# A change to a kernel

A Trainium2 kernel in raw Bass. Each change is traced through the code before it is run; then its result is given, and at the end why.

## The inputs

From the reference program:

~~~python
D_MODEL = 1024
BATCH = 1
SEQ = 2048
DEPTH = 1
MLA_HEADS = 8
MLA_Q_RANK = 256
MLA_KV_RANK = 128
MLA_NOPE_DIM = 64
MLA_ROPE_DIM = 32
MLA_QK_DIM = MLA_NOPE_DIM + MLA_ROPE_DIM
MLA_V_DIM = 64
MLA_WIDTH = MLA_HEADS * MLA_V_DIM
DSA_HEADS = 8
DSA_KV_HEADS = 2
DSA_HEAD_DIM = 64
DSA_WIDTH = DSA_HEADS * DSA_HEAD_DIM
DSA_ROT_DIM = DSA_HEAD_DIM // 4
IDX_HEADS = 8
IDX_DIM = 32
IDX_ROT_DIM = IDX_DIM // 4
INDEX_TOPK_MAX = 256
ROPE_THETA = 500000.0
Q_BLOCK = 128
NORM_EPS = 1e-6
IN_SPLITS = (
    MLA_Q_RANK, MLA_KV_RANK, MLA_ROPE_DIM, MLA_WIDTH,
    DSA_HEADS * DSA_HEAD_DIM, DSA_KV_HEADS * DSA_HEAD_DIM,
    DSA_KV_HEADS * DSA_HEAD_DIM, DSA_WIDTH,
    IDX_HEADS * IDX_DIM, IDX_DIM, IDX_HEADS,
    D_MODEL, D_MODEL,
)
D_IN = sum(IN_SPLITS)
N_MIXERS = 4
EPS = 1e-6
NEG = -1e30
BIG = 1e30
T5_BUCKETS = 32
T5_MAX_DIST = 128
ATTN_HEADS = 16
HEAD_DIM = D_MODEL // ATTN_HEADS
KV_HEADS = 4
GQA = ATTN_HEADS // KV_HEADS
SWA_WINDOW = 128
RWKV_HEAD = 64
def setup_inputs(seed=0):
    out = dict(first_inputs(seed))
    for name, value in second_inputs(seed + 1).items():
        if name != "x":
            out[name + "_2"] = value
    return out
def setup_inputs(seed=0):
    import zlib
    import numpy as np
    out = dict(_drawn_inputs(seed))
    spreads = {}
    factors = {'norm_gain': 8.0,
     'b_merge': 8.0,
     'mla_q_norm': 8.0,
     'mla_kv_norm': 8.0,
     'mla_q_gain': 8.0,
     'mla_k_gain': 8.0,
     'dsa_q_gain': 8.0,
     'dsa_k_gain': 8.0,
     'norm_g_2': 5.798,
     'a_sinks_2': 64.0}
    for name, (base, spread) in spreads.items():
        noise = np.random.default_rng([zlib.crc32(name.encode()), seed]).standard_normal(out[name].shape)
        drawn = base * np.exp(spread * noise) if base else spread * noise
        out[name] = __import__('jax').numpy.asarray(drawn.astype(out[name].dtype))
    for name, factor in factors.items():
        out[name] = (out[name] * factor).astype(out[name].dtype)
    return out
~~~

## The kernel

This version passes the check below. Parts that the changes do not touch are left out, as marked.

~~~python
import math
from contextlib import ExitStack
import numpy as np
import concourse.bass as bass
from concourse import mybir
from concourse.alu_op_type import AluOpType as ALU
F32 = mybir.dt.float32
F32R = mybir.dt.float32r
BF16 = mybir.dt.bfloat16
I32 = mybir.dt.int32
ACT = mybir.ActivationFunctionType
AX = mybir.AxisListType
P = 128
T = 2048
# ... lines 15 to 17 left out
GT = 512
NG = T // GT
EPS = 1e-6
H = 8
QK, NOPE, ROPE_M = 96, 64, 32
# ... lines 23 to 32 left out
WH, WKV, WG = 16, 4, 4
# ... lines 34 to 36 left out
class Sems:
    def __init__(self, nc):
        self.nc, self.live = nc, []
    def __call__(self, name, count=None):
        if count is None:
            self.live.append(self.nc.alloc_semaphore(name=name))
            return self.live[-1]
        return [self(f"{name}{i}") for i in range(count)]
    def end_stage(self):
        self.nc.clear_and_free_semaphores(self.live)
        self.nc.all_engine_barrier()
        self.live = []
# ... lines 49 to 91 left out
def stage_front(nc, sem, ident, a, h_dram, qkT, qbT, kbT, qiT, kiT, va, vb, wi, bias, mla):
# ... lines 93 to 95 left out
    place = lambda t, b: 6 * t + BLOCKS.index(b)
    S = 4
    stores_of = lambda z: 96 if BLOCKS[z % 6] == 5 else 32
    stored_until = lambda z: sum(stores_of(y) for y in range(z % S, z, S))
    with ExitStack() as c:
# ... lines 101 to 159 left out
        t_stored = sem("b_t_stored", S)
# ... lines 161 to 167 left out
        def free(eng, use):
            eng.wait_ge(released[ring[use] % 3], ring[use] // 3 + 1)
        def is_turned(eng, use):
            eng.wait_ge(turned, ring[use] + 1)
# ... lines 172 to 184 left out
        def _(sp):
# ... lines 186 to 230 left out
            for n in range(n_slots + 1):
                i, s = divmod(n, 12)
                if n == 12 * NT + 1:
                    sp.wait_ge(projected, 3 * NT)
                    for z in range(6 * 4 - S, 6 * 4):
                        sp.wait_ge(t_stored[z % S], stored_until(z) + stores_of(z))
# ... lines 237 to 247 left out
            for z in range(6 * NT - S, 6 * NT):
                sp.wait_ge(t_stored[z % S], stored_until(z) + stores_of(z))
            sp.wait_ge(v_stored, 32 * NT)
        @block.scalar
        def _(act):
# ... lines 253 to 294 left out
            def turn(use):
# ... lines 296 to 313 left out
                else:
                    z = place(t, j)
                    if z >= S:
                        act.wait_ge(t_stored[z % S], stored_until(z))
# ... lines 318 to 399 left out
        def _(dve):
# ... lines 401 to 410 left out
            def turn(use):
# ... lines 412 to 426 left out
                else:
                    z = place(t, j)
                    dve.wait_ge(t_hi, z + 1)
                    for r0, x0, x1 in turned_parts(j):
                        last = nc.vector.tensor_tensor(tl[0:r0, z % S, x0:x1], src[0:r0, x0:x1],
                                                       th[0:r0, z % S, x0:x1].bitcast(F32), ALU.subtract)
                    last.then_inc(done, 1)
            def evacuate(t, x):
                p = p_p[:, (3 * t + x) % 2]
                if x == 0:
                    dve.wait_ge(c_squared, 2 * t + 2)
                    for y, n in enumerate((256, 128)):
# ... lines 439 to 468 left out
            def norms(t):
# ... lines 470 to 476 left out
                if t == NT - 1:
                    dve.wait_ge(const_in, 16 * 5)
                    dve.drain()
                    for n, (h0, h1) in enumerate(((0, H), (H, H + KV))):
# ... lines 481 to 488 left out
            for n, (rd, f0) in enumerate(FREQS):
# ... lines 490 to 540 left out
        def _(pool):
# ... lines 542 to 579 left out
            def store_h(t):
                for half in range(2):
                    free(pool, ("X", t, half))
# ... lines 583 to 585 left out
            def spread_k(t):
                pool.wait_ge(c_kept, t + 1)
                if t >= 2:
                    is_turned(pool, ("B", t - 2, 3))
# ... lines 590 to 600 left out
            def gains(t):
# ... lines 602 to 608 left out
                for n, (h0, h1) in enumerate(((0, H), (H, H + KV)) if t < NT - 1 else ()):
# ... lines 610 to 635 left out
        def _(pe):
            def turn(use):
                kind, t, j = use
                r = ring[use]
                if kind == "X":
                    pe.wait_ge(x_normed, t + 1)
                    blocks = [(P, xt[:, t % 2, (4 * j + x) * P:(4 * j + x + 1) * P]) for x in range(4)]
                elif kind == "C":
                    pe.wait_ge(c_kept, t + 1)
                    blocks = [(P, cc[:, x * P:(x + 1) * P]) for x in range(3)]
                elif j < 4:
                    pe.wait_ge(roped, t + 1)
                    blocks = [(P, qk[:, t % 2, QK * (4 * j + x):QK * (4 * j + x) + P]) for x in range(4)]
                else:
# ... lines 650 to 652 left out
                    blocks = [(P, x[:, y * P:(y + 1) * P]) for y in range(4)] if j == 4 else [
# ... lines 654 to 656 left out
                for x, (r0, src) in enumerate(blocks):
                    last = nc.tensor.transpose(p_t[0:r0, r % 3, x * P:(x + 1) * P], src, ident[:])
                last.then_inc(turned, 1)
            def project(t, x, part):
                use, w = 3 * t + x, PARTS[x][1]
                if part == 0:
                    if x == 0:
                        free(pe, ("X", t, 0))
                        free(pe, ("X", t, 1))
                    if use >= 2:
                        read = use - 2
                        if read % 3 == 0:
                            pe.wait_ge(c_squared, 2 * (read // 3) + 2)
                        elif read % 3 == 1:
                            pe.wait_ge(v_lo, 3 * (read // 3) + 1)
                        else:
                            pe.wait_ge(p_kept, 2 * (read // 3) + 2)
# ... lines 674 to 680 left out
            def up_project(t, u):
                use = 4 * t + u
                if u == 0:
                    free(pe, ("C", t, 0))
# ... lines 685 to 688 left out
                if use >= 3:
                    tile, read = divmod(use - 3, 4)
                    if read < 2:
                        pe.wait_ge(q_up, 4 * tile + read + 1)
                    else:
                        pe.wait_ge(v_lo, 3 * tile + read)
# ... lines 695 to 709 left out
                if i < NT:
                    project(i, s // 4, s % 4)
                if n == 9:
                    bias.tensor(pe)
                if front_up(n) is not None:
                    up_project(*front_up(n))
                if front_turn(n) is not None:
                    turn(front_turn(n))
# ... lines 718 to 730 stand in the diff
    def act_start(self, act): ...
    def pool_start(self, pool): ...
    def wait_bias(self, dve, n, s): ...
    def place_probs(self, space, r):
        return space(f"{self.tag}_probs{r}", [P, self.rooms[r]])
    def sync_unit(self, sp, n): ...
    def sync_end(self, sp): ...
    rooms = (4 * T, 4 * T)
def probs_places(units, rooms):
    at, covers, live = [], [], []
    r, c = 0, 0
    for n, u in enumerate(units):
        at.append([])
        covers.append([])
        for s, keys in enumerate(u["keys"]):
            if c + keys > rooms[r]:
                r, c = (r + 1) % len(rooms), 0
            under = [x for x in live if x[0] == r and x[1] < c + keys and c < x[2]]
            live = [x for x in live if x not in under] + [(r, c, c + keys, n, s)]
            at[n].append((r, c))
            covers[n].append(max((x[3:] for x in under), default=None))
            c += keys
    return at, covers
def last_place(unit, s):
    return max(place for place, (j, s0) in enumerate(unit["blocks"]) if s0 <= s)
def exp_pieces(unit, s, width):
    keys = unit["keys"][s]
    if keys <= width:
# ... lines 759 to 813 stand in the diff
    n_halved = [sum(halved(m) for m in range(n)) for n in range(len(units) + 1)]
    piece = {step[1:4]: x for x, step in enumerate(step for step in steps if step[0] == "S")}
    last_piece = lambda n, s: -(-units[n]["keys"][s] // GT) - 1
    n_b = [sum(len(u["blocks"]) for u in units[:n]) for n in range(len(units) + 1)]
    A = layer.score_banks
    B = 6 - A
    ring = lambda n, place: (n_b[n] + n + place) % B
    n_sub = lambda n, s: 4 * n + s
    with ExitStack() as c:
        sb = lambda n, s, d=F32: space(f"{tag}_{n}", s, d)
        rooms = [layer.place_probs(space, r) for r in range(len(layer.rooms))]
        maxes = sb("maxes", [P, R, 4, 4])
        shift = sb("shift", [P, R, 4])
        th = sb("th", [P, S, GT], F32R)
        tl = sb("tl", [P, S, GT], F32R)
        sums = sb("sums", [P, R, 2, 4])
        inv = sb("inv", [P, 2, 4])
        spread = sb("spread", [P, 2, GT])
        halves = sb("halves", [P, 2, GT])
        lower = sb("lower", [HD, GT])
        ot = sb("ot", [HD, 2, GT])
        p_s = c.enter_context(nc.psum_tensor(f"{tag}_p_s", [P, A, GT], F32))
        p_t = c.enter_context(nc.psum_tensor(f"{tag}_p_t", [P, B, GT], F32))
        p_o = c.enter_context(nc.psum_tensor(f"{tag}_p_o", [P, 2, GT], F32))
        scored, moved, shifted, exped, turned, hi_done, lo_done, multiplied, inverted, inv_turned, spread_done, weighed, out_done = (
            sem(f"{tag}_{n}") for n in ("scored", "moved", "shifted", "exped", "turned", "hi_done",
                                        "lo_done", "multiplied", "inverted", "inv_turned", "spread_done",
                                        "weighed", "out_done"))
        stored, lowered, totaled = sem(f"{tag}_stored", 2), sem(f"{tag}_lowered"), sem(f"{tag}_totaled")
        n_s = [sum(-(-k // GT) for u in units[:n] for k in u["keys"]) for n in range(len(units) + 1)]
        output_read = weighed if layer.packed else out_done
        layer.setup(nc, sem, space, dict(exped=exped, inverted=inverted, multiplied=multiplied, moved=moved,
                                            lo_done=lo_done, n_b=n_b, n_s=n_s, stored=stored))
        block = c.enter_context(nc.Block())
        def probs(n, s, k0, w):
            r, c0 = places[n][s]
            return rooms[r][:, c0 + k0:c0 + k0 + w]
        @block.sync
        def _(sp):
            ahead = layer.ahead
            for n in range(ahead):
                layer.load(sp, n)
            for n in range(len(units)):
                if n + ahead < len(units):
                    layer.load(sp, n + ahead)
                if n >= 1:
                    sp.wait_ge(out_done, n)
                    sp.dma_start(layer.store(n - 1), ot[:, (n - 1) % 2]).then_inc(stored[(n - 1) % 2], 16)
                layer.sync_unit(sp, n)
            n = len(units) - 1
            sp.wait_ge(out_done, n + 1)
            sp.dma_start(layer.store(n), ot[:, n % 2]).then_inc(stored[n % 2], 16)
            for p in range(2):
                sp.wait_ge(stored[p], 16 * len(range(p, len(units), 2)))
            layer.sync_end(sp)
        @block.tensor
        def _(pe):
            layer.pe_start(pe)
            i = 0
            behind = []
            def multiply():
                n, place, j, s0 = behind.pop(0)
                b = n_b[n] + place
                if place == 0:
                    layer.wait_values(pe, n)
# ... lines 879 to 881 left out
                out = p_o[:, n % 2, s0 * P:GT]
                v, last = layer.values(n, j), place == len(units[n]["blocks"]) - 1
                hi, lo = th[:, b % S, s0 * P:GT], tl[:, b % S, s0 * P:GT]
                if layer.packed:
# ... lines 886 to 894 left out
            def wait_bank(n, place):
                r = n_b[n] + n + place - B
                if r < 0:
                    return
                m = max(x for x in range(n + 1) if n_b[x] + x <= r)
                if r - n_b[m] - m == len(units[m]["blocks"]):
# ... lines 901 to 903 left out
            for step in steps:
                if step[0] == "S":
                    _, n, s, ch, k0, w, last = step
                    if s == 0 and ch == 0:
                        layer.wait_scores(pe, n)
                    if i >= A:
                        pe.wait_ge(moved, i - A + 1)
                    layer.scores(p_s[:, i % A, 0:w], n, s, k0, w).then_inc(scored, 1)
                    i += 1
                elif step[0] == "B":
                    _, n, place, j, s0 = step
# ... lines 915 to 917 left out
                    for s in range(s0, 4):
                        last = nc.tensor.transpose(p_t[:, ring(n, place), s * P:(s + 1) * P],
                                                   probs(n, s, j * P, P), ident[:])
                    last.then_inc(turned, 1)
                    behind.append((n, place, j, s0))
                    if len(behind) > layer.lag:
                        multiply()
                elif step[0] == "V":
                    n = step[1]
                    place = len(units[n]["blocks"])
# ... lines 928 to 933 left out
            while behind:
                multiply()
        @block.vector
        def _(dve):
            layer.dve_start(dve)
            i = 0
            for step in steps:
                if step[0] == "S":
                    _, n, s, ch, k0, w, last = step
                    if ch == 0:
                        layer.wait_bias(dve, n, s)
                        if covers[n][s]:
                            m, x = covers[n][s]
                            dve.wait_ge(turned, n_b[m] + last_place(units[m], x) + 1)
                        if n >= R:
                            dve.wait_ge(shifted, n_sub(n - R, s) + 1)
                    so_far = -3e38
                    if ch >= 2:
                        dve.wait_ge(moved, piece[n, s, ch - 2] + 1)
                        so_far = maxes[:, n % R, s, ch - 2:ch - 1]
                    dve.wait_ge(scored, i + 1)
                    nc.vector.tensor_tensor_reduce(
                        out=probs(n, s, k0, w), in0=p_s[:, i % A, 0:w],
                        in1=layer.bias(n, s, k0, w), scale=1.0, scalar=so_far,
                        op0=ALU.add, op1=ALU.max, accum_out=maxes[:, n % R, s, ch:ch + 1]).then_inc(moved, 1)
                    i += 1
                elif step[0] == "B":
                    _, n, place, j, s0 = step
                    b = n_b[n] + place
                    if b >= S:
                        dve.wait_ge(multiplied, b - S + 1)
                    dve.wait_ge(hi_done, b + 1)
                    nc.vector.tensor_tensor(tl[:, b % S, s0 * P:GT], p_t[:, ring(n, place), s0 * P:GT],
                                            th[:, b % S, s0 * P:GT].bitcast(F32),
                                            ALU.subtract).then_inc(lo_done, 1)
                    if place == 0:
# ... lines 970 to 975 left out
                        nc.vector.reciprocal(inv[:, n % 2], sums[:, n % R, 0]).then_inc(inverted, 1)
                elif step[0] == "O":
                    n = step[1]
                    dve.wait_ge(multiplied, n_b[n + 1])
                    dve.wait_ge(spread_done, n + 1)
                    if not layer.packed:
# ... lines 982 to 991 left out
        def _(act):
            layer.act_start(act)
            for step in steps:
                if step[0] == "E":
                    _, n, s, e = step
                    k0, w = exp_pieces(units[n], s, layer.exp_width)[e]
                    act.wait_ge(shifted, n_sub(n, s) + 1)
                    if n >= R and s == 0:
                        act.wait_ge(inverted, n - R + 1)
                    nc.scalar.activation(probs(n, s, k0, w), probs(n, s, k0, w), ACT.Exp, bias=shift[:, n % R, s:s + 1],
                                         scale=layer.scale, accum_out=sums[:, n % R, e, s:s + 1]).then_inc(exped, 1)
                elif step[0] == "B":
                    _, n, place, j, s0 = step
                    b = n_b[n] + place
                    act.wait_ge(turned, b + 1)
                    if b >= S:
                        act.wait_ge(multiplied, b - S + 1)
                    nc.scalar.activation(th[:, b % S, s0 * P:GT], p_t[:, ring(n, place), s0 * P:GT],
                                         ACT.Copy).then_inc(hi_done, 1)
                elif step[0] == "V":
# ... lines 1012 to 1015 left out
                    nc.scalar.activation(spread[:, n % 2], p_t[:, ring(n, len(units[n]["blocks"]))],
                                         ACT.Copy).then_inc(spread_done, 1)
        @block.gpsimd
        def _(pool):
            layer.pool_start(pool)
            n_shifted = n_totaled = 0
            for step in steps:
                if step[0] == "S" and step[6]:
                    _, n, s, ch = step[:4]
                    n_shifted += 1
                    m = maxes[:, n % R, s, ch:ch + 1]
                    pool.wait_ge(moved, piece[n, s, ch] + 1)
                    if n >= R:
                        pool.wait_ge(exped, n_exp[n - R, s])
                    if ch:
                        nc.gpsimd.tensor_scalar(shift[:, n % R, s:s + 1], m, maxes[:, n % R, s, ch - 1:ch],
                                                -layer.scale, ALU.max, ALU.mult).then_inc(shifted, 1)
                    else:
                        nc.gpsimd.tensor_scalar(shift[:, n % R, s:s + 1], m, -layer.scale, None,
                                                ALU.mult).then_inc(shifted, 1)
                elif step[0] == "B" and step[2] == 0 and halved(step[1]):
# ... lines 1037 to 1039 left out
                    nc.gpsimd.tensor_tensor(sums[:, n % R, 0], sums[:, n % R, 0], sums[:, n % R, 1],
                                            ALU.add).then_inc(totaled, 1)
                elif step[0] == "O" and layer.packed:
# ... lines 1043 to 1055 left out
class Mla(Attention):
    scale = QK ** -0.5
    tag = "mla"
    def __init__(self, nc, qkT, va, oT, bias_job, at, lo_odd):
        self.nc, self.qkT, self.va, self.oT, self.bias_job, self.at = nc, qkT, va, oT, bias_job, at
        self.of = [(h, NG - 1 - g if h % 2 else g) for h in range(H) for g in range(NG)]
        self.units = [dict(keys=[P * (NG * g + s + 1) for s in range(4)],
                           blocks=[(j, max(0, j - 4 * g)) for j in range(4 * g + 4)])
                      for _, g in self.of]
        pairs = {("hi", 0): at, ("hi", 1): at + 7 * H_HALF // 4, ("lo", 0): at + H_HALF, ("lo", 1): lo_odd}
        self.q, self.k = ([[nc.alloc_sbuf_tensor_at(f"mla_{x}_{half}{p}", [QK, T], F32R,
                                                    offset=pairs[half, p] + H_HALF // 8 * z) for p in range(2)]
                           for half in ("hi", "lo")] for z, x in enumerate("qk"))
        self.v = nc.alloc_sbuf_tensor_at("mla_v", [P, 2, NT, P], F32R, offset=at + H_HALF // 4)
        self.first_in = [nc.alloc_semaphore(name=f"mla_first_in{g}") for g in range(NG)]
    def place_probs(self, space, r):
        return self.nc.alloc_sbuf_tensor_at(f"mla_probs{r}", [P, 4 * T], F32,
                                            offset=self.at + (5 * r + 2) * H_HALF // 4 - r * H_HALF // 2)
    def setup(self, nc, sem, space, sems):
        sb = lambda n, s, d=F32: space(f"mla_{n}", s, d)
        self.sems = sems
        self.none = sb("none", [P, GT])
        self.causal = sb("causal", [P, GT])
        self.in_ = sem("mla_in", 2)
        self.bias_made = sem("mla_bias_made")
        self.bias_job.start_spread(sem)
    def pool_start(self, pool):
        g = self.nc.gpsimd
# ... lines 1084 to 1091 left out
    def sync_unit(self, sp, n):
        if n % NG == 2 and n // NG < self.bias_job.pieces:
# ... lines 1094 to 1096 left out
        if n == NG * (H - 1):
            sp.wait_ge(self.sems["multiplied"], self.sems["n_b"][n])
# ... lines 1099 to 1104 left out
    def load_unit(self, sp, n):
        h, g = n // NG, n % NG
        p = h % 2
        if h == 0:
            at, blocks = slice(g * GT, (g + 1) * GT), slice(4 * g, 4 * g + 4)
            done = self.first_in[g]
        elif g == 0:
            at, blocks, done = slice(0, T), slice(0, NT), self.in_[p]
        else:
            return
        if h >= 2 and g == 0:
            sp.wait_ge(self.sems["multiplied"], self.sems["n_b"][NG * (h - 1)])
# ... lines 1117 to 1119 left out
        sp.dma_start(self.v[:, p, blocks].bitcast(F32),
# ... lines 1121 to 1128 left out
    def scores(self, out, n, s, k0, w):
        p, t = n // NG % 2, self.of[n][1] * 4 + s
        q = [x[p][:, t * P:(t + 1) * P] for x in self.q]
        k = [x[p][:, k0:k0 + w] for x in self.k]
        return mm3(self.nc.tensor, out, q, k, start=True, stop=True)
    def bias(self, n, s, k0, w):
        if k0 + w == self.units[n]["keys"][s]:
# ... lines 1136 to 1146 left out
def gate_chunks():
    return [(c0 + P * j, row + P * j, func, j if biased else None)
            for c0, row, func, count, biased in ((C_GA, 0, ACT.Silu, 4, False), (C_GB, 512, ACT.Silu, 4, False),
                                                 (C_MA, 1024, ACT.Sigmoid, 16, True))
            for j in range(count)]
H_HALF = NT * KD * P * 4
PAIRED = 2
def gate_order():
    first = [(n, g) for g in range(NG) for n in range(PAIRED)]
    return first + [(n, g) for n in range(PAIRED, len(gate_chunks())) for g in range(NG)]
def index_steps(tiles, chunks):
    order = gate_order()
    total = len(order) * KD
    keys = lambda t: P * (t + 1)
    after_top = lambda t: 8 + int(5 * keys(t) / T)
    selection = lambda t: 4 + 6.5e-3 * keys(t)
    GATE = 0.68
    cost = [8.5e-3 * keys(tiles[0])] + [8.5e-3 * (keys(t) + keys(b)) + 7 for b, t in zip(tiles, tiles[1:])] + [
        8.5e-3 * keys(tiles[-1]) + 16]
    steps, given = [("W", 0), ("W", 1)], 0
    def give(count):
        nonlocal given
        for _ in range(min(count, total - given)):
            u, k = divmod(given, KD)
            steps.append(("G", u, k))
            given += 1
            chunk, g = order[u]
            if k == KD - 1:
                if (chunk, g) == (0, NG - 1):
                    steps.append(("W", 2))
                elif (chunk, g) == (2, 1):
                    steps.append(("W", 3))
                elif g == 0 and 3 <= chunk < len(gate_chunks()) - 1:
                    steps.append(("W", chunk + 1))
    passed = 0
    for n, t in enumerate(tiles + [None]):
        before, after = tiles[n - 1] if n else None, tiles[n - 2] if n >= 2 else None
        passed += cost[n]
        share = int((total - 4) * passed / sum(cost) + 0.5) - given
        marks = []
        if t is not None:
            heads = [("I", t, h, k0, width) for h in range(H) for k0, width in chunks(t)]
            begin = 0.6 * min(0.5, selection(after) / (share * GATE)) if after is not None else 0
            marks += [(begin + (1 - begin) * (x + 0.5) / len(heads), 1, step) for x, step in enumerate(heads)]
        if before is not None:
            marks += [((i + 0.5) / HALVINGS * 0.95, 0, ("H", before, i)) for i in range(HALVINGS)]
        if after is not None:
            marks.append((after_top(after) / share, 2, ("R", after)))
        done = 0
        for place, _, step in sorted(marks):
            give(int(place * share) - done)
            done = int(place * share)
            steps.append(step)
        give(share - done)
        if t is not None:
            steps.append(("M", t))
        if before is not None:
            steps.append(("T", before))
    give(total)
    steps.append(("R", tiles[-1]))
    return steps
def index_tiles():
    return list(range(NT - 1, TOPK // P - 1, -1))
class IndexInputs:
    def __init__(self, nc, space, at, qiT, kiT, wi, h_dram, w_in, b_merge):
        self.nc, self.qiT, self.kiT, self.wi, self.h_dram, self.w_in, self.b_merge = (
            nc, qiT, kiT, wi, h_dram, w_in, b_merge)
        self.hT = [nc.alloc_sbuf_tensor_at(f"i_hT_{n}", [P, NT, KD, P], F32R, offset=at + H_HALF * x)
                   for x, n in enumerate(("hi", "lo"))]
        sb = lambda n, s, d=F32: space(f"i_{n}", s, d)
        self.q = sb("q", [P, 2, H, P], F32R)
        self.k = sb("k", [P, T], F32R)
# ... lines 1219 to 1237 left out
    def load_w(self, sp, n):
        c0 = gate_chunks()[n][0]
        sp.dma_start(self.ws[:], self.w_in[:, c0:c0 + P].rearrange("(k p) n -> p k n", p=P))\
# ... lines 1241 to 1256 left out
def stage_index(nc, sem, ident, given, space, mask, gates, after):
    with ExitStack() as c:
        sb = lambda n, s, d=F32: space(f"i_{n}", s, d)
# ... lines 1260 to 1263 left out
        last_ob = nc.alloc_sbuf_tensor_at("i_last_ob", [P, GT], F32, offset=space.ranges[0][0] - 4 * GT)
        ob = sb("ob", [P, 2, GT])
        relu = sb("relu", [P, 3, WIDE])
        score = sb("score", [P, 2, T + 8])
        above = sb("above", [P, T], BF16)
        bias = sb("bias", [P, T], BF16)
# ... lines 1270 to 1292 left out
        consts, scored, relued, summed, masked, started, signed, stepped, counted, turned, made, fixed = (
            sem(f"i_{n}") for n in ("consts", "scored", "relued", "summed", "masked", "started", "signed",
                                    "stepped", "counted", "turned", "made", "fixed"))
        block = c.enter_context(nc.Block())
        def chunks(t):
            keys = P * (t + 1)
            return [(k0, min(WIDE, keys - k0)) for k0 in range(0, keys, WIDE)]
        tiles = index_tiles()
        place = {t: x for x, t in enumerate(tiles)}
        steps = index_steps(tiles, chunks)
# ... lines 1303 to 1311 left out
        def _(sp):
# ... lines 1313 to 1317 left out
            for u, (n, g) in enumerate(order):
# ... lines 1319 to 1332 left out
        def _(pe):
            pe.wait_ge(k_in, 80)
            n = 0
            for step in steps:
                if step[0] == "I":
                    _, t, h, k0, width = step
                    x = place[t]
                    if h == 0 and k0 == 0:
# ... lines 1341 to 1343 left out
                    for y in range(0, width, GT):
                        z = min(GT, width - y)
                        last = nc.tensor.matmul(p_s[:, n % 2, y:y + z], q[:, x % 2, h],
                                                k[:, k0 + y:k0 + y + z], start=True, stop=True)
                    last.then_inc(scored, 1)
                    n += 1
                elif step[0] == "R":
                    pe.wait_ge(counted, place[step[1]] + 1)
                    nc.tensor.transpose(p_l[0:1, 0:P], left[:], ident[:]).then_inc(turned, 1)
# ... lines 1353 to 1366 left out
        def _(act):
            act.wait_ge(bias_in, 16)
            n = 0
            for step in steps:
                if step[0] == "I":
                    width = step[4]
# ... lines 1373 to 1375 left out
                    nc.scalar.activation(relu[:, n % 3, 0:width], p_s[:, n % 2, 0:width],
# ... lines 1377 to 1406 left out
        def _(pool):
# ... lines 1408 to 1443 left out
            for x, t in enumerate(tiles):
# ... lines 1445 to 1455 left out
        def _(dve):
# ... lines 1457 to 1461 left out
            for step in steps:
# ... lines 1463 to 1468 left out
                if step[0] in ("G", "H", "R"):
# ... lines 1470 to 1473 left out
                if step[0] == "I":
                    _, _, h, k0, width = step
                    dve.wait_ge(relued, n + 1)
                    r, acc = relu[:, n % 3, 0:width], score[:, x % 2, k0:k0 + width]
# ... lines 1478 to 1498 left out
                elif step[0] == "T":
# ... lines 1500 to 1517 left out
                    dve.wait_ge(turned, x + 1)
# ... lines 1519 to 1536 left out
                        nc.vector.tensor_tensor(best[:], best[:], taken[:], ALU.mult)
                        nc.vector.tensor_scalar(gone[:], taken[:], 1.0, -SENTINEL, ALU.subtract, ALU.mult)
                        dve.drain()
                        nc.vector.tensor_tensor(best[:], best[:], gone[:], ALU.add)
                        dve.drain()
                        nc.vector.match_replace(out=whole, in_to_replace=best[:], in_values=whole, imm_value=NEG)
                        dve.drain()
                    nc.vector.tensor_scalar(bias[:, 0:keys], s, NEG / 2, NEG, ALU.is_ge,
                                            ALU.mult).then_inc(made, 1)
# ... lines 1546 to 1552 stand in the diff
        self.q = early("dsa_q", [P, 2, H, P], F32R)
        self.m = early("dsa_mask", [P, 2, T], BF16)
        self.k_lo = late("dsa_k_lo", [P, KV, T], F32R)
        self.v = late("dsa_v", [P, NT, KV, P], F32R)
        self.q_in, self.m_in, self.kv_in = ([nc.alloc_semaphore(name=f"dsa_{n}{x}") for x in range(count)]
                                            for n, count in (("q_in", 2), ("m_in", 2), ("kv_in", 2)))
        self.units = [dict(keys=[P * (t + 1)] * 4, blocks=[(j, 0) for j in range(t + 1)])
                      for t in range(NT) for g in range(KV)]
    def setup(self, nc, sem, space, sems):
        self.sems = sems
    pieces = (slice(0, GT), slice(GT, T))
# ... lines 1564 to 1568 left out
    def load_late(self, sp):
        for x, at in enumerate(self.pieces):
# ... lines 1571 to 1573 left out
    def load_keys(self, sp, x, dst, half):
        at = self.pieces[x]
# ... lines 1576 to 1587 left out
        at, keys = slice(t * P, (t + 1) * P), P * (t + 1)
# ... lines 1589 to 1607 left out
    def scores(self, out, n, s, k0, w):
        t, g = n // KV, n % KV
        q = self.q[:, t % 2, 4 * g + s]
        self.nc.tensor.matmul(out, q, self.k_hi[:, g, k0:k0 + w], start=True, stop=False)
        return self.nc.tensor.matmul(out, q, self.k_lo[:, g, k0:k0 + w], start=False, stop=True)
    def bias(self, n, s, k0, w):
        return self.m[:, n // KV % 2, k0:k0 + w]
# ... lines 1615 to 1630 left out
class BiasJob:
    pieces = 4
# ... lines 1633 to 1657 left out
    def store(self, sp, piece):
        n = P // self.pieces
        sp.dma_start(self.spread[:, piece * n:(piece + 1) * n],
                     self.row[:].unsqueeze(1).broadcast_to([WH, n, 3 * P])).then_inc(self.stored, 16)
    def finish(self, sp):
        sp.wait_ge(self.stored, 16 * self.pieces)
BAND_SCALE = HD ** -0.5
UNITS = NT * WKV
CHUNKS = 3
# ... lines 1667 to 1684 left out
class FinalInputs:
    def __init__(self, nc, at, band, w_z, hT, oT):
        self.w_z, self.hT, self.oT, self.gain = w_z, hT, oT, band.gain
        self.zh, self.zl = (nc.alloc_sbuf_tensor_at(f"f_z{half}", [P, KD, D], F32R, offset=at + 2 * BAND_W * x)
                            for x, half in enumerate("hl"))
        self.hs = nc.alloc_sbuf_tensor_at("f_hs", [P, 2, 2, KD, 2 * P], F32R, offset=at + 4 * BAND_W)
        self.x = nc.alloc_sbuf_tensor_at("f_x", [P, 2, D], F32, offset=at + 6 * BAND_W)
        self.a = nc.alloc_sbuf_tensor_at("f_a", [P, KD, 2 * P], F32, offset=at + 6 * BAND_W + 8192)
        spare = [nc.alloc_sbuf_tensor_at(f"f_z_raw{x}", [P, D], F32, offset=at + 5 * BAND_W + 4096 * x) for x in range(4)]
# ... lines 1694 to 1706 left out
def stage_banded(nc, sem, ident, x1, rs, band, spread, hT, oT, at, final):
    n_slots = 3 * (UNITS + 7)
    uses = [("X", 0, 0), ("X", 0, 1)]
    for n in range(n_slots):
        if band_block(n) is not None:
            uses.append(("B",) + band_block(n))
        uses += band_turns(n)
    ring = {use: r for r, use in enumerate(uses)}
    with ExitStack() as c:
        space = Space(nc, (at + 6 * BAND_W + 8192, nc.sbuf_usable_end))
        sb = lambda n, s, d=F32: space(f"win_{n}", s, d)
# ... lines 1718 to 1734 left out
        maxes, shift, sink_arg, e_sink, sums, total = (
            sb(n, [P, 3, 4]) for n in ("maxes", "shift", "sink_arg", "e_sink", "sums", "total"))
# ... lines 1737 to 1745 left out
        (bias_in, w_hi, w_split, x_hi, projected, k_dup, v_hi, q_hi, evacuated, turned, k_hi,
         scored, moved, shifted, sink_shifted, exped, p_hi, multiplied, summed, inverted, x_normed, normed, lowered,
         out_done) = (
            sem(f"win_{n}") for n in
            ("bias_in", "w_hi", "w_split", "x_hi", "projected", "k_dup", "v_hi", "q_hi",
             "evacuated", "turned", "k_hi", "scored", "moved", "shifted", "sink_shifted", "exped", "p_hi",
             "multiplied", "summed", "inverted", "x_normed", "normed", "lowered", "out_done"))
        block = c.enter_context(nc.Block())
        last_slot, late = 12 * NT + 2, CHUNKS - 1
# ... lines 1755 to 1759 left out
        def free(eng, use):
            eng.wait_ge(released[ring[use] % 3], ring[use] // 3 + 1)
        def is_turned(eng, use):
            eng.wait_ge(turned, ring[use] + 1)
        @block.sync
        def _(sp):
# ... lines 1766 to 1769 left out
            for n in range(KD // 2):
                sp.dma_start(raw[n], band.w_qkv[late * KD // 2 + n]).then_inc(w_in_done[n], 16)
# ... lines 1772 to 1802 left out
        def _(pool):
# ... lines 1804 to 1806 left out
            def store_x(t):
                for half in range(2):
                    free(pool, ("X", t, half))
# ... lines 1810 to 1823 left out
            def add_sinks(u):
# ... lines 1825 to 1827 left out
                nc.gpsimd.tensor_tensor(total[:, u % 3], sums[:, u % 3], e_sink[:, u % 3], ALU.add)\
# ... lines 1829 to 1852 left out
        def _(pe):
            def turn(use):
                kind, t, j = use
                r = ring[use]
                if kind == "X":
                    pe.wait_ge(x_normed, t + 1)
                    blocks = [xt[:, t % 2, (4 * j + x) * P:(4 * j + x + 1) * P] for x in range(4)]
                elif kind == "K":
                    pe.wait_ge(k_dup, t + 1)
                    blocks = [kd[:, x].rearrange("p a d -> p (a d)") for x in range(4)]
                else:
                    pe.wait_ge(evacuated, CHUNKS * t + j // 2 + 2)
                    blocks = [qs[:, j // 2, 4 * (j % 2) + x].bitcast(F32) for x in range(4)]
                if r >= 3:
                    pe.wait_ge(released[r % 3], r // 3)
                for x, src in enumerate(blocks):
                    last = nc.tensor.transpose(p_t[:, r % 3, x * P:(x + 1) * P], src, ident[:])
                last.then_inc(turned, 1)
            def project(t, ch, part):
                use = CHUNKS * t + ch
                if part == 0:
                    if ch == 0:
                        free(pe, ("X", t, 0))
# ... lines 1876 to 1899 left out
            def turn_probs(u, j):
# ... lines 1901 to 1907 left out
                last.then_inc(turned, 1)
            def values(u):
                t, g = divmod(u, WKV)
                blocks = [(1, t % 4)] if t == 0 else [(0, (t - 1) % 4), (1, t % 4)]
# ... lines 1912 to 1937 left out
        def _(act):
# ... lines 1939 to 2014 left out
            for k in range(KD):
                act.wait_ge(w_in_done[k // 2], 16)
                nc.scalar.activation(wh[late][:, k], raw_of(k), ACT.Copy, scale=gain[:, k:k + 1]).then_inc(w_hi, 1)
# ... lines 2018 to 2033 left out
        def _(dve):
# ... lines 2035 to 2070 left out
            def largest(u):
                g, k0 = u % WKV, first_key(u)
# ... lines 2073 to 2088 left out
            def invert(u):
# ... lines 2090 to 2092 left out
                nc.vector.reciprocal(inv[:, u % 3], total[:, u % 3]).then_inc(inverted, 1)
# ... lines 2094 to 2131 left out
BAND_W = 16384
# ... lines 2133 to 2162 left out
        at = slice(g * 2 * P, (g + 1) * 2 * P)
# ... lines 2164 to 2177 left out
def stage_merge(nc, sem, given, gates, w_out, residual, out, rs, at, band):
# ... lines 2179 to 2181 left out
    with ExitStack() as c:
        space = Space(nc, (at, at + 5 * BAND_W), (at + 6 * BAND_W, at + 11 * BAND_W - 8192), (at + 5 * BAND_W, at + 6 * BAND_W),
# ... lines 2184 to 2460 left out
def stage_final(nc, sem, given, x1, w_out, final_gain, out, at):
# ... lines 2462 to 2464 left out
    with ExitStack() as c:
        space = Space(nc, (at + 6 * BAND_W + 16384, nc.sbuf_usable_end))
# ... lines 2467 to 2635 left out
def program(nc, a, out):
    with ExitStack() as c:
# ... lines 2638 to 2651 left out
        with ExitStack() as c1:
            bias = BiasJob(nc, c1, a["one_hot"], a["t5_table_2"], spread)
            at, end = -(-nc.sbuf_base // 64) * 64, nc.sbuf_usable_end
            rest = Space(nc, (at + 2 * H_HALF, end))
# ... lines 2656 to 2662 left out
            stage_attention(nc, sem, "mla", ident, mla, Space(nc, (kept + H_HALF // 4, end)))
# ... lines 2664 to 2667 left out
        stage_index(nc, sem, ident, index_in, Space(nc, (kept, end)), mask, gates, dsa)
# ... lines 2669 to 2674 left out
        at = -(-nc.sbuf_base // 64) * 64
# ... lines 2676 to 2690 left out
    for part, (columns, _) in enumerate(PARTS):
        for c0, n, at in columns:
# ... lines 2693 to 2723 left out
~~~

## The check

Each version is built for the chip and then run in the instruction-level simulator with its race detector on. The run must end, and the outputs must be finite and agree with the reference within bounds. A version can fail by a data race, a semaphore race, a deadlock, NaN or inf, wrong values, a read of memory that it has not written, or a refusal by the build. The simulator fills memory that was never written with NaN and refuses most reads of bytes that still belong to an earlier tile.

## Change 1, to the kernel above

~~~diff
--- before.py
+++ after.py
@@ -718,13 +718,13 @@
 class Attention:
     width = T
     ahead = 4
+    lead = 8
     output_late = 3
     split_ring = 4
     lag = 3
     score_banks = 3
     packed = True
     small = 4
-    trail = 4
     exp_width = 2 * GT
     def pe_start(self, pe): ...
     def dve_start(self, dve): ...
@@ -759,55 +759,46 @@
         return [(0, keys)]
     half = -(-keys // (2 * P)) * P
     return [(0, half), (half, keys - half)]
-def schedule(units, covers, trail, output_late, exp_width):
-    ticks, first, read = [], [], {}
-    for n, u in enumerate(units):
-        first.append(len(ticks))
-        for place, (j, s0) in enumerate(u["blocks"]):
-            read[n, place] = len(ticks) + 1
-            ticks.append(("B", n, place, j, s0))
-        ticks.append(("V", n))
-    pieces, at, begin = [], 0, -trail
-    for n, u in enumerate(units):
-        mine = [("S", n, s, c, k0, min(GT, keys - k0), k0 + GT >= keys)
-                for s, keys in enumerate(u["keys"]) for c, k0 in enumerate(range(0, keys, GT))]
-        end = max(first[n] - trail, begin)
-        for x, step in enumerate(mine):
-            covered = covers[n][step[2]]
-            free = read[covered[0], last_place(units[covered[0]], covered[1])] if covered else 0
-            at = max(at, free, begin + (x + 1) * (end - begin) // len(mine))
-            assert at <= first[n]
-            pieces.append((at, step))
-        begin = end
-    steps, exps, late = [], [], []
+def schedule(units, behind, lead, output_late, exp_width):
+    steps, late = [], []
     blocks = 0
-    def take_scores():
-        step = pieces.pop(0)[1]
-        steps.append(step)
-        if step[6]:
-            _, n, s = step[:3]
-            exps.extend([len(steps), ("E", n, s, e)] for e in range(len(exp_pieces(units[n], s, exp_width))))
-    def take_exp():
-        steps.append(exps.pop(0)[1])
-    for x, tick in enumerate(ticks):
-        while pieces and pieces[0][0] <= x:
+    for n in range(len(units) + behind):
+        m = n - behind
+        s_steps = []
+        if n < len(units):
+            for s in range(4):
+                keys = units[n]["keys"][s]
+                for c, k0 in enumerate(range(0, keys, GT)):
+                    s_steps.append(("S", n, s, c, k0, min(GT, keys - k0), k0 + GT >= keys))
+        b_steps = [("B", m, i, j, s0) for i, (j, s0) in enumerate(units[m]["blocks"])] + [("V", m)] if m >= 0 else []
+        pending = []
+        def take_scores():
+            nonlocal pending
+            step = s_steps.pop(0)
+            steps.append(step)
+            steps.extend(pending)
+            pending = [("E", n, step[2], e) for e in range(len(exp_pieces(units[n], step[2], exp_width)))] if step[6] else []
+        for _ in range(min(lead, len(s_steps))):
             take_scores()
-        while exps and (tick[0] == "B" and tick[2] == 0 and exps[0][1][1] == tick[1]):
-            take_exp()
-        steps.append(tick)
-        blocks += tick[0] == "B"
-        if exps and exps[0][0] < len(steps) - 1:
-            take_exp()
-        while late and late[0][1] <= blocks:
-            steps.append(("O", late.pop(0)[0]))
-        if tick[0] == "V":
-            late.append((tick[1], blocks + output_late))
+        total, rest = len(b_steps), len(s_steps)
+        for x in range(total):
+            steps.append(b_steps[x])
+            blocks += steps[-1][0] == "B"
+            while late and late[0][1] <= blocks:
+                steps.append(("O", late.pop(0)[0]))
+            while s_steps and (rest - len(s_steps)) * total < (x + 1) * rest:
+                take_scores()
+        while s_steps:
+            take_scores()
+        steps += pending
+        if m >= 0:
+            late.append((m, blocks + output_late))
     return steps + [("O", n) for n, _ in late]
 def stage_attention(nc, sem, tag, ident, layer, space):
     units = layer.units
     R, S = layer.small, layer.split_ring
     places, covers = probs_places(units, layer.rooms)
-    steps = schedule(units, covers, layer.trail, layer.output_late, layer.exp_width)
+    steps = schedule(units, 1, layer.lead, layer.output_late, layer.exp_width)
     exps = [step[1:] for step in steps if step[0] == "E"]
     n_exp = {(n, s): x + 1 for x, (n, s, e) in enumerate(exps)}
     halved = lambda n: len(exp_pieces(units[n], 0, layer.exp_width)) > 1
@@ -1546,7 +1537,6 @@
 class Dsa(Attention):
     scale = HD ** -0.5
     tag = "dsa"
-    rooms = (4 * T, 5 * T)
     def __init__(self, nc, qbT, kbT, vb, mask, oT, early, late):
         self.nc, self.qbT, self.kbT, self.vb, self.mask, self.oT = nc, qbT, kbT, vb, mask, oT
         self.k_hi = early("dsa_k_hi", [P, KV, T], F32R)
~~~

### Trace

1. The diff, hunk by hunk.
   - `Attention`: adds `lead = 8` and removes `trail = 4`.
   - `schedule`: the tick list, `read`, `free` and the assert go. Scores of unit n are now dealt out among the blocks of unit n-1, 8 pieces first. "E" steps follow one score piece later, and "O" steps come by block count.
   - `stage_attention`: calls `schedule(units, 1, layer.lead, ...)`, so `covers` no longer reaches it. The engines still use `covers`.
   - `Dsa`: `rooms = (4 * T, 5 * T)` is removed and the inherited `(4 * T, 4 * T)` applies. The second probs tensor shrinks by T fp32, which is 8192 bytes per partition.

2. Names. `trail` is gone from the class and from the call. Inside `schedule`, `behind`, `lead`, `blocks` and `late` are all defined. `take_scores` reads `s_steps` from the enclosing scope and declares `pending` nonlocal. The build meets no missing name here, and space only shrinks.

3. "E" order. After the last piece of sub-tile s, its E steps sit in `pending` and are emitted after the next S. The tail is emitted by `steps += pending` before the next iteration, whose first B is of that same unit. Each exp therefore precedes the transposes that read its row. This closes.

4. "O" order. Unit m enters `late` at blocks + 3 at the end of iteration m+1. O(m) then comes after three more blocks, as with the old `output_late`. PE drains `behind` at lag 3, so the multiplies of m are issued by the third block of m+1. DVE's `wait_ge(multiplied, n_b[n + 1])` at that point depends only on B steps already emitted. This closes.

5. Does a score ever have to wait for a block that now stands later in the list? DVE at ch == 0 runs `dve.wait_ge(turned, n_b[m] + last_place(units[m], x) + 1)` whenever `covers[n][s]` is set. The removed `at = max(at, free, ...)` delayed such a piece until that block had been issued. The new dealer ignores it. A cover from n-2 or earlier is safe, since those blocks all lie in earlier iterations. A cover from n-1 needs its place worked out.

6. Placement for Mla, in units of 128 columns with rooms of 64. `of` gives g = 0,1,2,3,3,2,1,0,...
   - n=0 (1,2,3,4): room 0, 0-10.
   - n=1 (5,6,7,8): room 0, 10-36.
   - n=2 (9,10,11,12): room 0, 36-45 and 45-55. Then 55+11 = 66 > 64, so room 1, 0-11 and 11-23.
   - n=3 (13,14,15,16): room 1, 23-36 and 36-50. Then 65 > 64, so room 0, 0-15 and 15-31. The covers are units 0 and 1, which is safe.
   - n=4 (13,14,15,16): room 0, 31-44 and 44-58 over units 1 and 2. Then 73 > 64, so room 1, 0-15 over unit 2, and 15-31.
   
   The live pieces in room 1 at that last step include (3,0) at 23-36, and 23 < 31 and 15 < 36. So `covers[4][3] = (3, 0)`, a cover from n-1.

7. What the wait asks. Unit 3 has blocks `(j, max(0, j - 12))`. The last with s0 <= 0 is j = 12, so `last_place` is 12. With n_b[3] = 4+8+12 = 24, DVE at S(4,3,ch 0) waits turned >= 37, which is the transpose of B(3,12).

8. Where S(4,3,0) stands. Unit 4 has 4+4+4+4 = 16 pieces, since 1664, 1792, 1920 and 2048 columns each take 4. Eight are the lead, so rest = 8. b_steps is 16 B plus V, total = 17. S(4,3,0) has index 12, taken when 4 have been dealt: 4*17 = 68 < (x+1)*8 gives x = 8. The order is B(3,8), S(4,3,0), B(3,9), ... DVE therefore stands at S(4,3,0) with lo_done for places 0 to 8 only. Its subtraction for B(3,9) comes afterwards in its own stream.

9. Can PE still reach the transpose of B(3,12) without DVE?
   - Score banks: piece 13 follows x = 10 (85 < 88) and piece 14 follows x = 12 (102 < 104). Pieces 12 to 14 need `moved` only up to piece 11, so scores do not stop PE.
   - Multiplies: lag is 3, so B(3,11) triggers the multiply of place 8, which DVE has finished.
   - Transpose banks: A = 3 and B = 6 - A = 3, with `ring = (n_b[n] + n + place) % B`. Place 12 uses the bank of place 9. `wait_bank` forms `r = n_b[n] + n + place - B`, exactly place 9's slot. Its final wait is left out. The reader it must protect is printed: DVE's `tensor_tensor(tl..., p_t[:, ring(n, place), ...], ...).then_inc(lo_done, 1)`, issued after S(4,3,0).
   
   Hence DVE needs the transpose of place 12, place 12 needs the bank that DVE frees at place 9, and place 9 stands behind DVE's blocked wait. The Trainium skill's PSUM page says that bank access must be guarded by semaphores, so a working ring must hold that wait.

10. Is there a cycle closed by printed lines alone, in case step 9's hidden wait differs? Dsa places eight pieces of each size k = 1..16. Carrying the cursor on, unit 25 has its sub-tile 0 in room 1 at 13-26. Unit 26's sub-tile 3 wraps to room 1 at 0-14, so it covers (25,0). At the end unit 30 starts at room 0, 15-31, and unit 31's sub-tile 3 wraps to room 0, 0-16, covering (30,0). All Dsa blocks have s0 = 0, so it waits for B(30,15). There S(31,3,0) follows x = 8 and piece 15 follows x = 14 (119 < 120). PE's `wait_ge(moved, i - A + 1)` for piece 15 requires piece 12, which is the blocked one, before B(30,15). That cycle is printed in full: moved against turned.

11. Can ACT or Pool break the cycle? Neither increments `turned`, `moved` or `lo_done`. The ScalarE and VectorE queues are strict FIFO by the Trainium skill's PSUM page, so DVE cannot pass its blocked wait. Nothing does.

12. Weighing. The orphaned cover wait is met first in the Mla stage at unit 4, and again in Dsa. It comes from static program order, so every timing hits it. No unordered access is met earlier, because the kept waits still guard the rooms. The forecast is a hang, with DVE on `turned` and PE on what DVE has yet to do.

Verdict before the run: it deadlocks (chance of passing: 4 in 100).

### Result

The version deadlocked.

~~~text
DeadlockException: Deadlock detected!
simulate(): machine quiescent with 40 timeline(s) still parked — deadlock:
  core 0 I-10677: parked on SemWait { wait: SyncWait { sync_type: semaphore, id: 120, ant_name: Some("mla_turned"), wait_mode: sem_ge_imm, wait_value: Some(37), wait_reg: None }, receive_overhead_ns: 11 }
  core 0 I-12698: parked on SemWait { wait: SyncWait { sync_type: semaphore, id: 120, ant_name: Some("mla_turned"), wait_mode: sem_ge_imm, wait_value: Some(37), wait_reg: None }, receive_overhead_ns: 4 }
  core 0 I-14074: parked on SemWait { wait: SyncWait { sync_type: semaphore, id: 117, ant_name: Some("mla_moved"), wait_mode: sem_ge_imm, wait_value: Some(56), wait_reg: None }, receive_overhead_ns: 8 }
  core 0 I-6060: parked on SemWait { wait: SyncWait { sync_type: semaphore, id: 123, ant_name: Some("mla_multiplied"), wait_mode: sem_ge_imm, wait_value: Some(40), wait_reg: None }, receive_overhead_ns: 0 }
  core 0 I-6713: parked on SemWait { wait: SyncWait { sync_type: semaphore, id: 122, ant_name: Some("mla_lo_done"), wait_mode: sem_ge_imm, wait_value: Some(34), wait_reg: None }, receive_overhead_ns: 29 }
[cut]
~~~

## Trying a fix

Steps 7 to 9 found it: `mla_turned` 37 is DVE's wait at S(4,3,0), also ACT's for B(3,12); `mla_lo_done` 34 is PE needing place 9. Pool's `mla_moved` 56 and sync's `mla_multiplied` 40 follow. The dealer must hold covered pieces; that also mends step 10's Dsa cases.

~~~diff
--- before.py
+++ after.py
@@ -760,9 +760,10 @@
     half = -(-keys // (2 * P)) * P
     return [(0, half), (half, keys - half)]
-def schedule(units, behind, lead, output_late, exp_width):
+def schedule(units, covers, behind, lead, output_late, exp_width):
     steps, late = [], []
     blocks = 0
     for n in range(len(units) + behind):
         m = n - behind
+        first = blocks
         s_steps = []
         if n < len(units):
@@ -773,4 +774,7 @@
         b_steps = [("B", m, i, j, s0) for i, (j, s0) in enumerate(units[m]["blocks"])] + [("V", m)] if m >= 0 else []
         pending = []
+        def held():
+            covered = covers[n][s_steps[0][2]]
+            return covered is not None and covered[0] == m and blocks - first <= last_place(units[m], covered[1])
         def take_scores():
             nonlocal pending
@@ -780,4 +784,6 @@
             pending = [("E", n, step[2], e) for e in range(len(exp_pieces(units[n], step[2], exp_width)))] if step[6] else []
         for _ in range(min(lead, len(s_steps))):
+            if held():
+                break
             take_scores()
         total, rest = len(b_steps), len(s_steps)
@@ -787,5 +793,5 @@
             while late and late[0][1] <= blocks:
                 steps.append(("O", late.pop(0)[0]))
-            while s_steps and (rest - len(s_steps)) * total < (x + 1) * rest:
+            while s_steps and not held() and (rest - len(s_steps)) * total < (x + 1) * rest:
                 take_scores()
         while s_steps:
@@ -799,5 +805,5 @@
     R, S = layer.small, layer.split_ring
     places, covers = probs_places(units, layer.rooms)
-    steps = schedule(units, 1, layer.lead, layer.output_late, layer.exp_width)
+    steps = schedule(units, covers, 1, layer.lead, layer.output_late, layer.exp_width)
     exps = [step[1:] for step in steps if step[0] == "E"]
     n_exp = {(n, s): x + 1 for x, (n, s, e) in enumerate(exps)}
~~~

S(4,3,0) now follows B(3,12), so `turned` 37 needs only earlier steps, and Dsa's unit 31 waits behind B(30,15). All blocks of the previous unit are issued before the final dealing loop, so no piece stays held. Counts come from the new list and no space is added. The remaining risk is a left-out load or hook wait that relied on scores running further ahead, or the changed Dsa placement; printed waits show neither. Chance of passing: 88 in 100.

The patched version passed the check.

The run confirms that holding a covered piece ends the deadlock in the simulator; the patched version was not run on a chip. The patch cures the fault and leaves every wait as it was. It gives up even dealing only where a cover lies in the previous unit. That DVE's side of Dsa's unit 31 is mended by the same test follows from the code, but no run tested Dsa alone. Reading `lo_done` 34 rests on the left-out end of `wait_bank`.

## Why change 1 failed

The rule, from the code's in-order streams, is that a wait may need only increments reachable without passing that wait. Before the change, `at = max(at, free, ...)` kept a covered piece behind the block that frees it. The Trainium skill's page on debugging hangs names unsatisfiable semaphore waits as a cause of hangs, so a chip would hang too (not run).

The trace in hindsight. The forecast was right. Steps 5 to 9 decided it: the cover `(3, 0)`, the threshold, the piece placed after B(3,8), and PE needing the bank of place 9. Step 9 rested on the left-out end of `wait_bank` and said so; `lo_done` 34, which is 24 + 9 + 1, agrees with it. The second cycle, in Dsa (step 10), recounts correctly. The failing version never reached it, since Mla stopped first, and it assumes that the printed `score_banks = 3` holds for Dsa. The patched version issues the covered piece after B(30,15), so that cycle cannot form.

To carry over. When a change reorders a static step list shared by several engines, check each kept wait against the new order: what it waits for must be reachable without any step that stands behind that wait on its own engine. A scheduler that stops taking the overlap table as input, while the waits still use it, is the sign seen here.
